# A change to a kernel

A Trainium2 kernel in raw Bass. Each change is traced through the code before it is run; then its result is given, and at the end why.

## The inputs

From the reference program:

~~~python
D_MODEL = 1024
BATCH = 1
SEQ = 256
DEPTH = 2
HGRN_HEADS = 4
HGRN_HEAD_DIM = 128
HGRN_WIDTH = HGRN_HEADS * HGRN_HEAD_DIM
HGRN_CHUNK = 64
SB_HEADS = 8
SB_HEAD_DIM = 64
SB_WIDTH = SB_HEADS * SB_HEAD_DIM
SB_BLOCK = 128
FFN_DIM = 3584
N_EXPERTS = 8
TOP_K = 2
RMS_EPS = 1e-6
IN_WIDTH = 4 * HGRN_WIDTH + 3 * SB_WIDTH + 2 * D_MODEL
GRID_W = 64
CTX_LEN = 256
HEAD_DIM = 64
MIX_WIDTH = D_MODEL
GROUP_WIDTH = MIX_WIDTH // 2
N_Q_HEADS = GROUP_WIDTH // HEAD_DIM
N_KV_HEADS = N_Q_HEADS // 4
KV_WIDTH = N_KV_HEADS * HEAD_DIM
HYENA_WIDTH = GROUP_WIDTH
HYENA_ORDER = 2
HYENA_SHORT_CONV = 3
HYENA_EMB = 33
HYENA_HIDDEN = 64
HYENA_DECAY_TARGET = 1e-2
HYENA_SHORT_DECAY_PCT = 0.3
HYENA_LONG_DECAY_PCT = 1.5
Q_BLOCK = 128
WINDOW = 128
NA_ROWS = 8
NA_COLS = 16
ROPE_THETA = 10000.0
EPS = 1e-6
NEG_INF = -1e30
N_EVEN = (DEPTH + 1) // 2
N_ODD = DEPTH // 2
EVEN_SPLITS = (GROUP_WIDTH, KV_WIDTH, KV_WIDTH, (HYENA_ORDER + 1) * HYENA_WIDTH, GROUP_WIDTH, HYENA_WIDTH)
def setup_inputs(seed=0):
    out = dict(first_inputs(seed))
    for name, value in second_inputs(seed + 1).items():
        if name != "x":
            out[name + "_2"] = value
    return out
def setup_inputs(seed=0):
    import zlib
    import numpy as np
    out = dict(_drawn_inputs(seed))
    spreads = {}
    factors = {'hgrn_lb_logits': 2.962,
     'hgrn_out_norm': 2.982,
     'glob_q_norm_2': 8.0,
     'glob_k_norm_2': 8.0,
     'hy_conv_b_2': 2.693,
     'win_q_norm_2': 8.0,
     'win_k_norm_2': 8.0,
     'win_sink_2': 8.0,
     'nat_q_norm_2': 8.0,
     'nat_k_norm_2': 8.0,
     'nat_rpb_2': 38.292}
    for name, (base, spread) in spreads.items():
        noise = np.random.default_rng([zlib.crc32(name.encode()), seed]).standard_normal(out[name].shape)
        drawn = base * np.exp(spread * noise) if base else spread * noise
        out[name] = jnp.asarray(drawn.astype(out[name].dtype))
    for name, factor in factors.items():
        out[name] = (out[name] * factor).astype(out[name].dtype)
    return out
~~~

## The kernel

This version passes the check below. Parts that the changes do not touch are left out, as marked.

~~~python
from contextlib import ExitStack
import numpy as np
# ... lines 3 to 8 stand in the diff
ALU = mybir.AluOpType
AX = mybir.AxisListType
P = 128
D = 1024
KD = D // P
S = 256
F = 3584
# ... lines 16 to 21 stand in the diff
IN1 = 22
IN2 = 13
ADA = 12
OUTP = 4
FSTEP = F // 256
FFN = 3 * FSTEP
LAYER1 = IN1 + OUTP + OUTP
BLOCK1 = LAYER1 + FFN + LAYER1 + E * FFN
# ... lines 30 to 33 left out
C_Q, C_K, C_V, C_HU, C_G, C_HG = 0, 4, 5, 6, 18, 22
# ... lines 35 to 43 left out
def constants():
# ... lines 45 to 48 left out
    c[:, K_1024:K_1024 + P] = 1.0 / D
# ... lines 50 to 90 left out
def two_blocks(nc, panels, x_in, ctx_in, consts_in, small_in, dft_in, decay_in, pos_in, w1_in, w2_in, w3_in,
               skip_in, rpb_in, out):
    stack = ExitStack()
    with stack:
        def sb(name, words, parts=P, dt=F32):
            return stack.enter_context(nc.sbuf_tensor(name, [parts, words], dt))
        sems = {}
        def sem(name):
            if name not in sems:
                sems[name] = stack.enter_context(nc.semaphore(name))
            return sems[name]
        seen = {}
        def nth(eng, name, k=1):
            key = (eng.engine, name)
            seen[key] = seen.get(key, 0) + k
            return seen[key]
# ... lines 107 to 115 stand in the diff
        rstd = sb("rstd", 512)
        ada = sb("ada", 48)
        ada_a = sb("ada_a", 16)
        cond = sb("cond", 16)
        lbs = sb("lbs", 32)
        stat = sb("stat", 16)
# ... lines 122 to 127 stand in the diff
        c3 = cT[:, :].rearrange("p (k n) -> p k n", k=KD)
        ones1 = cst[:, K_ONE:K_ONE + 1]
        eps1 = cst[:, K_EPS:K_EPS + 1]
        def K(at, n=P):
            return cst[:, at:at + n]
        def bank(b, n=1):
            return ps[:, b:b + n, :].rearrange("p b n -> p (b n)")
        def slot(p, a, b):
            s = p % RING
            return ring[:, s * PW + a:s * PW + b]
# ... lines 138 to 142 left out
        def attention_units(layer):
            us = []
            def gqa(c, half, qt, stream, kind):
                r = slice(half * 64, half * 64 + 64)
                first = 0 if stream == 0 else 2
                us.append(dict(
# ... lines 149 to 151 left out
                    v=lambda n: proj[:, C_V * 512 + (first + n) * P + half * 64:][:, 0:64],
# ... lines 153 to 155 left out
                    y=yT[r, c * 512 + stream * S + qt * P:][:, 0:P]))
            def neighbour(h, qt):
                half, c = h % 2, h // 2
                r = slice(half * 64, half * 64 + 64)
                us.append(dict(
# ... lines 161 to 165 left out
                    y=yT[r, (4 + c) * 512 + qt * P:][:, 0:P]))
# ... lines 167 to 183 left out
        def probs(i):
            return arena[:, 6144 + (i % 3) * 520:][:, 0:520]
        def probsT(i):
# ... lines 187 to 202 stand in the diff
                sp.dma_start(ring[:, s * PW:(s + 1) * PW], panels[bass.ds(p, 1), :, :].rearrange("a p n -> p (a n)")) \
                  .then_inc(LANDED[s], 16)
            sp.dma_start(xT[:, :], x_in).then_inc(sem("inputs_landed"), 16)
            sp.dma_start(sml[:, :], small_in).then_inc(sem("inputs_landed"), 16)
            sp.dma_start(cst[:, :], consts_in).then_inc(sem("inputs_landed"), 16)
            for s in range(RING):
                load(s, s)
            sp.dma_start(cT[:, :], ctx_in).then_inc(sem("context_landed"), 16)
            full = PANELS // RING
            with sp.Fori(1, full) as r:
                for s in range(RING):
                    sp.wait_ge(DONE, r * RING + (s - RING + 1))
                    load(r * RING + s, s)
            for p in range(full * RING, PANELS):
                sp.wait_ge(DONE, p - RING + 1)
                load(p, p % RING)
        @block.tensor
        def _(pe):
            at = [0]
            def mm(o, w, m, start, stop, skip=False):
                return nc.tensor.matmul(o, w, m, start=start, stop=stop, skip_group_check=skip)
            def landed(p, rounds=0):
                pe.wait_ge(LANDED[p % RING], 16 * (p // RING + 1) + rounds * 16)
            def take():
                p = at[0]
                at[0] += 1
                landed(p)
                return p
            def panel_T(p, b, n, rhs):
                for m in range(2):
                    o = bank(b)[:, m * 256:m * 256 + n] if n <= 256 else bank(b + m)
                    for k in range(KD):
                        last = mm(o, slot(p, k * 256 + m * P, k * 256 + (m + 1) * P), rhs(k), k == 0, k == KD - 1)
                return last
            def norm(streams=1):
                pe.wait_ge(sem("squares_ready"), nth(pe, "squares_ready"))
                for s in range(streams):
                    for k in range(KD):
                        last = mm(bank(0)[:, s * S:(s + 1) * S], K(K_1024), h3[:, k, s * S:(s + 1) * S],
                                  k == 0, k == KD - 1)
                last.then_inc(sem("mean_square_ready"), 1)
            def project1():
                pe.wait_ge(sem("h_ready"), nth(pe, "h_ready", KD))
                for p in range(IN1):
# ... lines 247 to 250 left out
                    if p < 18:
                        last = panel_T(q, p % 8, S, lambda k: h3[:, k, 0:S])
                    else:
                        for tb in range(2):
                            for k in range(KD):
                                last = mm(bank(p % 8)[:, tb * S:(tb + 1) * S], h3[:, k, tb * P:(tb + 1) * P],
                                          slot(q, k * 256, (k + 1) * 256), k == 0, k == KD - 1)
                    last.then_inc(DONE, 1)
# ... lines 259 to 299 left out
            def stick():
                pe.wait_ge(sem("hgrn_done"), nth(pe, "hgrn_done"))
                for g in range(2):
                    L = arena[:, g * 3072:g * 3072 + 1536]
                    W = arena[:, g * 3072 + 1536:(g + 1) * 3072]
# ... lines 305 to 323 left out
                    for i in range(4):
# ... lines 325 to 327 left out
                        w = W[:, i * 384:(i + 1) * 384]
# ... lines 329 to 331 left out
            def mix_out():
                pe.wait_ge(sem("o_a_ready"), nth(pe, "o_a_ready"))
                pe.wait_ge(sem("o_b_ready"), nth(pe, "o_b_ready", 2))
                for j in range(2):
                    for br in range(2):
                        q = take()
                        for m in range(4):
                            o = bank(4 * j + 2 * br + m // 2)[:, (m % 2) * S:(m % 2 + 1) * S]
                            for k in range(4):
                                last = mm(o, slot(q, k * 512 + m * P, k * 512 + (m + 1) * P),
                                          y3[:, 4 * br + k, 0:S], k == 0, k == 3)
                        last.then_inc(DONE, 1)
                pe.wait_ge(sem("mixed_ready"), nth(pe, "mixed_ready", 2))
                for j in range(OUTP):
                    panel_T(take(), j, S, lambda k: h3[:, k, 0:S]).then_inc(DONE, 1)
            def ffn(p0, e=0):
                hb = [arena[:, 1024:1536], arena[:, 1536:2048]]
                def up(p, f, r):
                    for j in range(2):
                        landed(p + j, r)
                        panel_T(p + j, 2 * j + f % 2, S, lambda k: h3[:, k, 0:S]).then_inc(DONE, 1)
                def down(p, f, r, count):
                    landed(p, r)
                    pe.wait_ge(sem("hidden_ready"), count)
                    for k in range(2):
                        for m in range(KD):
                            last = mm(bank(4 + m // 2)[:, (m % 2) * S:(m % 2 + 1) * S],
# ... lines 359 to 365 stand in the diff
                for b in range(4):
# ... lines 367 to 378 stand in the diff
                    for k in range(KD):
                        last = mm(bank(1)[:, tb * 8:tb * 8 + 8], h3[:, k, tb * P:(tb + 1) * P],
                                  sml[:, S_ROUT + k * 8:S_ROUT + k * 8 + 8], k == 0, k == KD - 1)
                last.then_inc(sem("logits_ready"), 1)
                for j in range(4):
# ... lines 384 to 386 left out
                    for c in range(4):
                        last = nc.tensor.transpose(bank(j)[:, c * P:(c + 1) * P],
                                                   h3[:, half * 4 + c, tb * P:(tb + 1) * P], K(K_ID))
# ... lines 390 to 405 left out
                last.then_inc(sem("slot_weights_ready"), 1)
# ... lines 407 to 409 left out
            def scatter(e, count):
                for j in range(4):
                    if j >= 2:
                        pe.wait_ge(sem("rows_added"), count + (j - 1))
                    for m in range(2):
                        c = 2 * j + m
                        last = mm(bank(6 + j % 2)[:, m * S:(m + 1) * S], yS[:, c * P:(c + 1) * P],
                                  G[:, bass.ds(e * S, S)], True, True)
# ... lines 418 to 444 stand in the diff
                        for tb in range(2):
                            last = mm(bank(2 + half)[:, c * P:(c + 1) * P],
                                      hN[:, tb * D + (half * 4 + c) * P:][:, 0:P],
                                      SEL[:, bass.ds(e * S + tb * P, P)], tb == 0, tb == 1)
# ... lines 449 to 476 stand in the diff
                project1()
                hgrn()
                stick()
                mix_out()
# ... lines 481 to 489 stand in the diff
                    many = pe.value_load(crowded[0:1, 0:1], min_val=0, max_val=1)
                    with pe.If(many == 1):
                        with pe.Fori(0, E) as e:
                            ffn(at[0], e)
                    with pe.Else():
                        with pe.Fori(0, E) as e:
                            compact_expert(at[0], e)
                        pe.wait_ge(sem("rows_copied"), E + 1)
                        scatter(E, 4 * E)
                    at[0] += E * FFN
            norm()
            def hyena_filters():
                h1 = proj[0:64, 2304:2560]
                h2 = proj[0:64, 2560:2816]
                pe.wait_ge(sem("filter_tables_landed"), nth(pe, "filter_tables_landed", 16 * 7))
# ... lines 505 to 531 left out
            def adaln():
                if at[0] == BLOCK1:
# ... lines 534 to 536 left out
                for p in range(ADA):
                    q = take()
                    for k in range(KD):
                        last = mm(bank(1 + p // 2)[0:2, (p % 2) * 256:(p % 2 + 1) * 256], cond[:, 2 * k:2 * k + 2],
                                  slot(q, k * 256, (k + 1) * 256), k == 0, k == KD - 1)
                    last.then_inc(DONE, 1)
# ... lines 543 to 547 left out
            def project2(layer):
                pe.wait_ge(sem("h_mod_ready"), nth(pe, "h_mod_ready", 2 * KD))
                for p in range(IN2):
# ... lines 551 to 556 left out
                    if layer == 1 and p in (7, 8):
                        for tb in range(4):
                            for k in range(KD):
                                last = mm(bank(b, 2)[:, tb * S:(tb + 1) * S], h3[:, k, tb * P:(tb + 1) * P],
                                          slot(q, k * 256, (k + 1) * 256), k == 0, k == KD - 1)
                    elif p == 2:
                        for k in range(KD):
                            mm(bank(b), slot(q, k * 256, k * 256 + P), h3[:, k, :], k == 0, k == KD - 1)
                        for tb in range(4):
                            for k in range(KD):
                                last = mm(bank(b + 1)[:, tb * P:(tb + 1) * P], h3[:, k, tb * P:(tb + 1) * P],
                                          slot(q, k * 256 + P, (k + 1) * 256), k == 0, k == KD - 1)
                    else:
                        for m in range(2):
                            for k in range(KD):
                                last = mm(bank(b + m)[:, 0:n], slot(q, k * 256 + m * P, k * 256 + (m + 1) * P),
                                          h3[:, k, 0:n], k == 0, k == KD - 1)
                    last.then_inc(DONE, 1)
# ... lines 575 to 673 left out
            def out2(layer):
                n = 512 if layer == 0 else S
                pe.wait_ge(sem("y2_ready"), nth(pe, "y2_ready"))
                for j in range(OUTP):
# ... lines 678 to 682 left out
                    last.then_inc(DONE, 1)
# ... lines 684 to 695 left out
        def _(act):
# ... lines 697 to 701 left out
            def f(o, i, fn, **kw):
                return nc.scalar.activation(o, i, fn, **kw)
            panel = [0]
            def multiplied(k):
                panel[0] += k
                act.wait_ge(DONE, panel[0])
            def norm(first=False, streams=1):
                if first:
# ... lines 710 to 712 left out
                if streams == 2:
                    act.wait_ge(sem("context_landed"), 16)
                    step(f(h3[:, :, 0:S], x3, ACT.Square))
                    f(h3[:, :, S:512], c3, ACT.Square).then_inc(sem("squares_ready"), 1)
                else:
                    f(h3[:, :, 0:S], x3, ACT.Square).then_inc(sem("squares_ready"), 1)
# ... lines 719 to 721 left out
            def project1():
                for p in range(0, IN1, 2):
                    multiplied(1)
                    o = proj[:, p * 512:(p + 1) * 512]
                    f(o, bank(p % 8), ACT.Copy, scale=0.125 if p * 2 in (SQ, SQ + 2) else 1.0) \
                        .then_inc(sem("proj_even_copied"), 1)
                    panel[0] += 1
            def hgrn(layer):
# ... lines 730 to 734 left out
                step(f(q, proj[:, HQ * S:(HQ + 4) * S], ACT.Silu))
                f(proj[:, HOG * S:(HOG + 4) * S], proj[:, HOG * S:(HOG + 4) * S], ACT.Silu) \
# ... lines 737 to 757 left out
                f(arena[:, 8192:8704], bank(4), ACT.Copy).then_inc(sem("cross_copied"), 1)
# ... lines 759 to 763 left out
            def stick():
                for g in range(2):
                    L = arena[:, g * 3072:g * 3072 + 1536]
                    W = arena[:, g * 3072 + 1536:(g + 1) * 3072]
# ... lines 768 to 772 left out
                    f(W, W, ACT.Exp).then_inc(sem("stick_exp_ready"), 1)
                    act.wait_ge(sem("stick_o_ready"), nth(act, "stick_o_ready"))
                    for c in range(2):
                        ins = f(y3[:, 4 + 2 * g + c, 0:S], bank(4 + g)[:, c * S:(c + 1) * S], ACT.Copy)
# ... lines 777 to 779 left out
            def ffn(p0, e=0):
                sg = [arena[:, 0:512], arena[:, 512:1024]]
                def silu(p, f_, more):
                    act.wait_ge(DONE, more + (p + 1))
                    f(sg[f_ % 2], bank(f_ % 2), ACT.Silu).then_inc(sem("gate_silu_ready"), 1)
                silu(p0, 0, e * FFN)
                with act.Fori(0, FSTEP // 2 - 1) as i:
# ... lines 787 to 812 stand in the diff
                norm(first=layer == 0)
                project1()
                hgrn(layer)
                stick()
# ... lines 817 to 823 stand in the diff
                    for tb in range(2):
                        ins = f(rt[:, 16 + 8 * tb:24 + 8 * tb], rt[:, 8 * tb:8 * tb + 8], ACT.Exp,
                                bias=rt[:, 34 + tb:35 + tb])
# ... lines 827 to 839 stand in the diff
                    f(G[:, S:], bank(4, 4), ACT.Copy).then_inc(sem("slot_weights_copied"), 1)
                    act.wait_ge(sem("crowded_ready"), nth(act, "crowded_ready"))
                    many = act.value_load(crowded[0:1, 0:1], min_val=0, max_val=1)
                    with act.If(many == 1):
                        with act.Fori(0, E) as e:
                            ffn(panel[0], e)
                    with act.Else():
                        with act.Fori(0, E) as e:
                            compact_expert(panel[0], e)
# ... lines 849 to 854 stand in the diff
                for _ in range(2):
                    act.wait_ge(sem("filter_phase_ready"), nth(act, "filter_phase_ready"))
                    src = proj[0:64, 2944:3200]
                    dst = proj[0:64, 2304:2560] if _ == 0 else proj[0:64, 2560:2816]
                    f(dst, src, ACT.Sin).then_inc(sem("filter_hidden_ready"), 1)
# ... lines 860 to 864 left out
            def project2(layer):
                for p in range(IN2):
# ... lines 867 to 874 left out
                    f(o, i, ACT.Copy).then_inc(sem("pair_copied"), 1)
            def qk_norm(layer):
# ... lines 877 to 893 left out
                f(gates, gates, ACT.Silu).then_inc(sem("y_gates_ready"), 1)
            def hyena():
                nat = proj[:, (C_HU + 4) * 512:(C_HU + 12) * 512]
                for j in range(8):
                    act.wait_ge(sem("natural_ready"), nth(act, "natural_ready"))
                    f(nat[:, j * 512:(j + 1) * 512], bank(j % 2), ACT.Copy).then_inc(sem("natural_copied"), 1)
            def attend(layer):
                us = attention_units(layer)
                n = len(us)
                def turned_copy(j):
# ... lines 904 to 907 left out
                    f(probsT(j)[:, 0:kk], bank(2 + j % 2)[:, 0:kk], ACT.Copy).then_inc(sem("probsT_ready"), 1)
                for i in range(n + 2):
                    if i < n:
# ... lines 911 to 914 left out
                        if u["kind"] != "plain":
# ... lines 916 to 918 left out
                            f(scores_sb(i)[:, S:512], bank(6 + i % 2)[:, 0:S], ACT.Copy, scale=0.125) \
# ... lines 920 to 939 left out
            for layer in range(2):
                panel[0] += ADA
                if layer == 1:
                    act.wait_ge(sem("y2_ready"), nth(act, "y2_ready"))
                    for h in range(8):
                        for r in range(4):
                            src = bass.AP(rpb_in.tensor, h * 465 + (7 - r) * 31 + 15 - 63, [[1, 64], [31, 4], [1, 64]])
                            dst = arena[(r % 2) * 64:(r % 2) * 64 + 64, (h * 2 + r // 2) * S:(h * 2 + r // 2 + 1) * S]
                            act.dma_start(dst.rearrange("p (a b) -> p a b", a=4), src) \
                               .then_inc(sem("position_bias_landed"), 16)
                act.wait_ge(DONE, panel[0])
                f(arena[0:2, 6144:9216], ps[0:2, 1:7, :].rearrange("p b n -> p (b n)"), ACT.Copy) \
# ... lines 952 to 963 left out
        def _(pool):
            pool.memset(zrow[:, :], 0.0).then_inc(sem("accumulators_free"), 1)
# ... lines 966 to 978 left out
            for o in range(2):
# ... lines 980 to 986 left out
                pool.tensor_tensor(hm, a[:, :, 0, :], a[:, :, 1, :], ALU.subtract).then_inc(sem("taps_combined"), 1)
        @block.vector
        def _(dve):
# ... lines 990 to 995 left out
            panel = [0]
            def multiplied(k):
                panel[0] += k
                dve.wait_ge(DONE, panel[0])
            def signal(ins, name):
                ins.then_inc(sem(name), 1)
                made[name] = made.get(name, 0) + 1
                dve.wait_ge(sem(name), made[name])
            made = {}
# ... lines 1005 to 1026 left out
            def hgrn(layer):
# ... lines 1028 to 1042 left out
                if layer == 0:
                    signal(V.tensor_tensor(e0, lf, z, ALU.subtract), "key_exponent_ready")
                else:
                    step(V.scalar_tensor_tensor(lbs[:, 8:12], lbs[:, 0:4], 0.0, lbs[:, 4:8], ALU.min, ALU.subtract))
                    step(V.tensor_tensor(lbs[:, 12:16], lbs[:, 8:12], lbs[:, 0:4], ALU.subtract))
                    rest = lbs[:, 12:16].unsqueeze(2).to_broadcast([P, 4, S])
                    step(V.tensor_tensor(e0, lf, z, ALU.subtract))
                    signal(V.tensor_tensor(heads(e0), heads(e0), rest, ALU.add), "key_exponent_ready")
                    less = lbs[:, 0:4].unsqueeze(2).to_broadcast([P, 4, S])
                    step(V.tensor_tensor(heads(lf), heads(lf), less, ALU.subtract))
# ... lines 1053 to 1073 left out
                for lv in range(8):
# ... lines 1075 to 1078 left out
                    signal(V.tensor_tensor(v(E[lv % 2]), v(b), v(b)[:, :, B - 1:B].to_broadcast([P, 512 // B, 2 * B]),
                                           ALU.subtract), "level_exponent_ready")
# ... lines 1081 to 1106 left out
            def stick():
                strict = K(K_STRICT).unsqueeze(1).to_broadcast([P, 4, P])
                for g in range(2):
                    L = arena[:, g * 3072:g * 3072 + 1536]
                    W = arena[:, g * 3072 + 1536:(g + 1) * 3072]
# ... lines 1112 to 1119 left out
                    signal(V.tensor_scalar(v(W), z, 0.0, None, ALU.min), "stick_exponent_ready")
                    dve.wait_ge(sem("stick_exp_ready"), nth(dve, "stick_exp_ready"))
                    step(V.tensor_tensor(v(W)[:, :, 0:P], v(W)[:, :, 0:P], strict, ALU.mult))
                    signal(V.tensor_tensor(v(W)[:, :, S:384], v(W)[:, :, S:384], strict, ALU.mult),
                           "stick_weights_ready")
            def mix_out():
                dve.wait_ge(sem("gates_ready"), nth(dve, "gates_ready"))
                for j in range(2):
# ... lines 1128 to 1133 left out
                    signal(V.tensor_tensor(h3[:, 4 * j:4 * j + 4, 0:S], v(ga), v(gb), ALU.add), "mixed_ready")
# ... lines 1135 to 1142 left out
            def ffn(p0, e=0):
                sg = [arena[:, 0:512], arena[:, 512:1024]]
                hb = [arena[:, 1024:1536], arena[:, 1536:2048]]
                def gated(p, f, more, count):
# ... lines 1147 to 1160 stand in the diff
                project1()
                hgrn(layer)
                stick()
# ... lines 1164 to 1172 stand in the diff
                        if j < 3:
                            step(ins)
                        else:
                            signal(ins, "x_done")
                    made["accumulators_free"] = 1
                    announce("accumulators_free")
# ... lines 1179 to 1184 left out
            for tb in range(2):
# ... lines 1186 to 1188 left out
                more = rt[:, 64:128].rearrange("p (a b) -> p a b", a=8)
                tie = rt[:, 128:192].rearrange("p (a b) -> p a b", a=8)
                low = K(K_LOW, 64).rearrange("p (a b) -> p a b", a=8)
                step(V.tensor_tensor(more, other, own, ALU.is_gt))
                step(V.tensor_tensor(tie, other, own, ALU.is_equal))
                step(V.tensor_tensor(tie, tie, low, ALU.mult))
                step(V.tensor_tensor(more, more, tie, ALU.add))
                step(V.tensor_reduce(rt[:, 40 + 8 * tb:48 + 8 * tb], more, AX.X, ALU.add))
# ... lines 1197 to 1225 left out
            for tb in range(2):
                step(V.tensor_tensor(sel4[:, :, tb, :], K(K_IOTA).unsqueeze(1).to_broadcast([P, 8, P]),
                                     place[:, 8 * tb:8 * tb + 8].unsqueeze(2).to_broadcast([P, 8, P]), ALU.is_equal))
# ... lines 1229 to 1253 stand in the diff
                    o = xT[:, j * 512:(j + 1) * 512]
                    V.tensor_tensor(o, o, bank(6 + j % 2), ALU.add).then_inc(sem("rows_added"), 1)
                dve.wait_ge(sem("rows_added"), count + 4)
            def dense_expert(e):
                ffn(panel[0], e)
# ... lines 1259 to 1264 left out
                announce("accumulators_free")
# ... lines 1266 to 1268 left out
            with dve.If(many == 1):
                with dve.Fori(0, E) as e:
                    dense_expert(e)
            with dve.Else():
                with dve.Fori(0, E) as e:
                    compact_expert(panel[0], e)
                add_rows(4 * E)
            panel[0] += E * FFN
# ... lines 1277 to 1279 left out
            def hyena_filters():
                dve.wait_ge(sem("filter_tables_landed"), nth(dve, "filter_tables_landed", 16 * 7))
                arg = proj[0:64, 2944:3200]
                turn = proj[0:64, 3200:3456]
                for n in range(2):
# ... lines 1285 to 1287 left out
                    step(V.tensor_scalar(turn, arg, 1.0 / (2 * PI), None, ALU.mult))
                    step(V.tensor_scalar(turn, turn, 12582912.0, None, ALU.add))
                    step(V.tensor_scalar(turn, turn, 12582912.0, None, ALU.subtract))
                    for part in (6.28125, 0.0019350051879882812, 3.019916050561733e-07):
                        step(V.scalar_tensor_tensor(arg, turn, -part, arg, ALU.mult, ALU.add))
# ... lines 1293 to 1312 left out
            def modulate(layer):
                dve.wait_ge(sem("context_landed"), 16)
                panel[0] += ADA
# ... lines 1316 to 1326 left out
                for k in range(KD):
                    for s, src in enumerate((x3, c3)):
                        o = h3[:, k, s * S:(s + 1) * S]
                        step(V.scalar_tensor_tensor(o, src[:, k, :], ada_a[:, 2 * k + s:2 * k + s + 1],
# ... lines 1331 to 1349 left out
            def hyena():
                dve.wait_ge(sem("y_gates_ready"), nth(dve, "y_gates_ready"))
                for j in range(12):
                    src = proj[:, (C_HU + j) * 512:(C_HU + j + 1) * 512].rearrange("p (s t) -> p s t", s=2)
                    dst = hT[:, j * 512:(j + 1) * 512] if j < 8 else proj[:, (C_HU + j - 8) * 512:(C_HU + j - 7) * 512]
# ... lines 1355 to 1464 left out
def kernel(**inputs):
# ... lines 1466 to 1469 left out
    at = 0
# ... lines 1471 to 1530 left out
    arrays = dict(
        panels=panels, x=tokens(a["x"]), ctx=tokens(a["ctx_2"]), consts=constants(), small=small, dft=dft_tables(),
        decay=decay_table(), position=position_table(), w1=a["hy_w1_2"][0], w2=a["hy_w2_2"][0], w3=a["hy_w3_2"][0],
        skip=a["hy_skip_2"].reshape(1024), rpb=a["nat_rpb_2"][0, :, :, ::-1].reshape(-1))
# ... lines 1535 to 1541 left out
~~~

## The check

Each version is built for the chip and then run in the instruction-level simulator with its race detector on. The run must end, and the outputs must be finite and agree with the reference within bounds. A version can fail by a data race, a semaphore race, a deadlock, NaN or inf, wrong values, a read of memory that it has not written, or a refusal by the build. The simulator fills memory that was never written with NaN and refuses most reads of bytes that still belong to an earlier tile. The race detector takes semaphore waits and drains, with what follows from them, as order. Queue order serves between TensorE's matmuls and transposes, except in the row-tile case below; on another engine it does not order a compute instruction's write after an earlier compute instruction's read, whatever the distance. It also counts as data races, when nothing orders them, two engines on one PSUM bank and 32-partition quadrant, reads included; two matmuls from different row tiles of one tiling mode into one bank and quadrant; and two Pool instructions in which different Q7 cores both read or both write the same 16 partitions, the cores being counted from each operand's start partition. A wait on an engine's compute instruction covers its earlier compute instructions. Most reads of SBUF or PSUM bytes last written under another tensor's name are refused, padding included.

## Change 1, to the kernel above

~~~diff
--- before.py
+++ after.py
@@ -3,6 +3,7 @@
 import concourse.bass as bass
 from concourse import mybir
 F32 = mybir.dt.float32
+F32R = mybir.dt.float32r
 BF16 = mybir.dt.bfloat16
 I32 = mybir.dt.int32
 ACT = mybir.ActivationFunctionType
@@ -16,6 +17,7 @@
 E = 8
 PW = 2048
 RING = 6
+SPLIT = 3
 EPS = 1e-6
 PI = float(np.pi)
 SLOTS = 128
@@ -107,9 +109,13 @@
         ring = sb("ring", RING * PW)
         xT = sb("xT", KD * S)
         cT = sb("cT", KD * S)
+        at_hT = nc.sbuf_base
         hT = sb("hT", KD * 512)
+        at_proj = nc.sbuf_base
         proj = sb("proj", 26 * 512)
+        at_yT = nc.sbuf_base
         yT = sb("yT", KD * 512)
+        at_arena = nc.sbuf_base
         arena = sb("arena", 9728)
         cst = sb("cst", K_N)
         sml = sb("sml", S_N)
@@ -122,6 +128,16 @@
         rt = sb("rt", 400)
         zrow = sb("zrow", 640, dt=BF16)
         ps = stack.enter_context(nc.psum_tensor("ps", [P, 8, 512], F32))
+        def over(name, at, first, words):
+            return nc.alloc_sbuf_tensor_at(name, [P, words], F32R, offset=at + 4 * first)
+        W_high = over("W_high", at_proj, 0, SPLIT * PW)
+        W_low = over("W_low", at_proj, SPLIT * PW, SPLIT * PW)
+        h_high = over("h_high", at_yT, 0, KD * S)
+        h_low = over("h_low", at_yT, KD * S, KD * S)
+        xe_high = over("xe_high", at_hT, 0, KD * P)
+        xe_low = over("xe_low", at_hT, KD * P, KD * P)
+        hid_high = over("hid_high", at_arena, 2048, 1024)
+        hid_low = over("hid_low", at_arena, 3072, 1024)
         h3 = hT[:, :].rearrange("p (k n) -> p k n", k=KD)
         y3 = yT[:, :].rearrange("p (k n) -> p k n", k=KD)
         x3 = xT[:, :].rearrange("p (k n) -> p k n", k=KD)
@@ -187,16 +203,18 @@
             return arena[:, 7704 + (i % 2) * 512:][:, 0:512]
         def scores_sb(i):
             return arena[:, 4096 + (i % 2) * 520:4096 + (i % 2) * 520 + 520]
-        hN = proj[:, 4096:6144]
-        xeT = proj[:, 6144:7168]
-        yS = proj[:, 7168:8192]
-        G = proj[:, 9216:11520]
+        hN = yT[:, 0:2048]
+        yS = yT[:, 2048:3072]
+        G = arena[:, 6144:8448]
         SEL = arena[:, 4096:6144]
         SELW = arena[:, 6144:8192]
         crowded = stack.enter_context(nc.sbuf_tensor("crowded", [1, 1], I32))
         block = stack.enter_context(nc.Block())
         LANDED = [sem(f"panel_landed_{s}") for s in range(RING)]
         DONE = sem("panels_multiplied")
+        def split(t, p, a, b):
+            s = p % SPLIT
+            return t[:, s * PW + a:s * PW + b]
         @block.sync
         def _(sp):
             def load(p, s):
@@ -359,7 +377,6 @@
                                       slot(p, k * D + m * P, k * D + (m + 1) * P),
                                       hb[f % 2][:, k * S:(k + 1) * S], False, True, True)
                     last.then_inc(DONE, 1)
-                h0 = hid[0]
                 er = e * (FFN // RING)
                 up(p0, 0, er)
                 pe.wait_ge(sem("accumulators_free"), e + accs[0])
@@ -367,12 +384,54 @@
                     mm(bank(4 + b), zrow[:, 0:P], zrow[:, P:640], True, False, True)
                 with pe.Fori(0, FSTEP // 2 - 1) as i:
                     up(p0 + 2, 1, er + i)
-                    down(p0 + 4, 0, er + i, e * FSTEP + i * 2 + (h0 + 1))
+                    down(p0 + 4, 0, er + i, e * FSTEP + i * 2 + 1)
                     up(p0 + 5, 0, er + i)
-                    down(p0 + 7, 1, er + i, e * FSTEP + i * 2 + (h0 + 2))
+                    down(p0 + 7, 1, er + i, e * FSTEP + i * 2 + 2)
                 up(p0 + 38, 1, er)
-                down(p0 + 40, 0, er, e * FSTEP + (h0 + FSTEP - 1))
-                down(p0 + 41, 1, er, e * FSTEP + (h0 + FSTEP))
+                down(p0 + 40, 0, er, e * FSTEP + (FSTEP - 1))
+                down(p0 + 41, 1, er, e * FSTEP + FSTEP)
+            def mm3(o, w, m, start, stop, skip=False):
+                mm(o, w[0], m[0], start, False, skip)
+                mm(o, w[0], m[1], False, False, skip)
+                return mm(o, w[1], m[0], False, stop, skip)
+            def W(p, a, b):
+                return split(W_high, p, a, b), split(W_low, p, a, b)
+            def dense_layer(p0):
+                def up(p, b, count):
+                    pe.wait_ge(sem("panel_split"), count)
+                    for m in range(2):
+                        for k in range(KD):
+                            last = mm3(bank(b)[:, m * S:(m + 1) * S], W(p, k * 256 + m * P, k * 256 + (m + 1) * P),
+                                       (h_high[:, k * S:(k + 1) * S], h_low[:, k * S:(k + 1) * S]),
+                                       k == 0, k == KD - 1)
+                    last.then_inc(DONE, 1)
+                def down(p, f, count, hidden):
+                    pe.wait_ge(sem("panel_split"), count)
+                    pe.wait_ge(sem("hidden_split"), hidden)
+                    for k in range(2):
+                        a = (f % 2) * 512 + k * S
+                        for m in range(KD):
+                            last = mm3(bank(4 + m // 2)[:, (m % 2) * S:(m % 2 + 1) * S],
+                                       W(p, k * D + m * P, k * D + (m + 1) * P),
+                                       (hid_high[:, a:a + S], hid_low[:, a:a + S]), False, True, True)
+                    last.then_inc(DONE, 1)
+                pe.wait_ge(sem("h_split"), nth(pe, "h_split", KD))
+                up(p0, 0, 1)
+                up(p0 + 1, 2, 2)
+                pe.wait_ge(sem("accumulators_free"), 1)
+                for b in range(4):
+                    mm(bank(4 + b), zrow[:, 0:P], zrow[:, P:640], True, False, True)
+                with pe.Fori(0, FSTEP // 2 - 1) as i:
+                    up(p0 + 2, 1, i * 6 + 3)
+                    up(p0 + 3, 3, i * 6 + 4)
+                    down(p0 + 4, 0, i * 6 + 5, i * 2 + 1)
+                    up(p0 + 5, 0, i * 6 + 6)
+                    up(p0 + 6, 2, i * 6 + 7)
+                    down(p0 + 7, 1, i * 6 + 8, i * 2 + 2)
+                up(p0 + 38, 1, 39)
+                up(p0 + 39, 3, 40)
+                down(p0 + 40, 0, 41, FSTEP - 1)
+                down(p0 + 41, 1, 42, FSTEP)
             def router():
                 pe.wait_ge(sem("h_ready"), nth(pe, "h_ready", KD))
                 for tb in range(2):
@@ -418,27 +477,28 @@
                     last.then_inc(sem("rows_spread"), 1)
             def compact_expert(p0, e):
                 hd = [arena[:, 1024:1280], arena[:, 1536:1792]]
-                hT2 = [arena[:, 1280:1536], arena[:, 1792:2048]]
-                er = e * (FFN // RING)
-                def up(p, b, r):
-                    landed(p, r)
+                e1 = e * FFN + FFN
+                f1 = e * FSTEP + FSTEP
+                def up(p, b, count):
+                    pe.wait_ge(sem("panel_split"), count)
                     for k in range(KD):
-                        last = mm(bank(b)[:, 0:S], xeT[:, k * P:(k + 1) * P], slot(p, k * 256, (k + 1) * 256),
-                                  k == 0, k == KD - 1)
+                        last = mm3(bank(b)[:, 0:S], (xe_high[:, k * P:(k + 1) * P], xe_low[:, k * P:(k + 1) * P]),
+                                   W(p, k * 256, (k + 1) * 256), k == 0, k == KD - 1)
                     last.then_inc(DONE, 1)
                 def turn(f, count):
-                    pe.wait_ge(sem("c_hidden_ready"), count)
+                    pe.wait_ge(sem("hidden_made"), count)
                     for k in range(2):
                         last = nc.tensor.transpose(bank(6)[:, k * P:(k + 1) * P], hd[f % 2][:, k * P:(k + 1) * P],
                                                    K(K_ID))
-                    last.then_inc(sem("c_hidden_turned"), 1)
-                def down(p, f, r, count):
-                    landed(p, r)
-                    pe.wait_ge(sem("c_hidden_copied"), count)
+                    last.then_inc(sem("hidden_turned"), 1)
+                def down(p, f, count, hidden):
+                    pe.wait_ge(sem("panel_split"), count)
+                    pe.wait_ge(sem("hidden_split"), hidden)
                     for k in range(2):
+                        a = (f % 2) * 512 + k * P
                         for n in range(2):
-                            last = mm(bank(4 + n), hT2[f % 2][:, k * P:(k + 1) * P],
-                                      slot(p, k * D + n * 512, k * D + (n + 1) * 512), False, True, True)
+                            last = mm3(bank(4 + n), (hid_high[:, a:a + P], hid_low[:, a:a + P]),
+                                       W(p, k * D + n * 512, k * D + (n + 1) * 512), False, True, True)
                     last.then_inc(DONE, 1)
                 for half in range(2):
                     for c in range(4):
@@ -449,28 +509,29 @@
                 last.then_inc(sem("tokens_gathered"), 1)
                 pe.wait_ge(sem("rows_copied"), e + 1)
                 scatter(e, e * 4)
-                pe.wait_ge(sem("tokens_copied"), e * 2 + 2)
-                up(p0, 0, er)
+                pe.wait_ge(sem("tokens_split"), e + 1)
+                up(p0, 0, e1 + 1)
                 for b in range(2):
                     mm(bank(4 + b), zrow[:, 0:P], zrow[:, P:640], True, False, True)
                 pe.wait_ge(sem("rows_added"), e * 4 + 4)
-                up(p0 + 1, 2, er)
+                up(p0 + 1, 2, e1 + 2)
                 with pe.Fori(0, FSTEP // 2 - 1) as i:
-                    up(p0 + 2, 1, er + i)
-                    turn(0, e * FSTEP + i * 2 + 1)
-                    up(p0 + 3, 3, er + i)
-                    down(p0 + 4, 0, er + i, e * FSTEP + i * 2 + 1)
-                    up(p0 + 5, 0, er + i)
-                    turn(1, e * FSTEP + i * 2 + 2)
-                    up(p0 + 6, 2, er + i)
-                    down(p0 + 7, 1, er + i, e * FSTEP + i * 2 + 2)
-                up(p0 + 38, 1, er)
-                turn(0, e * FSTEP + (FSTEP - 1))
-                up(p0 + 39, 3, er)
-                down(p0 + 40, 0, er, e * FSTEP + (FSTEP - 1))
-                turn(1, e * FSTEP + FSTEP)
-                down(p0 + 41, 1, er, e * FSTEP + FSTEP)
-            hid, accs = [0], [1]
+                    s, h = e1 + i * 6, f1 + i * 2
+                    up(p0 + 2, 1, s + 3)
+                    turn(0, h + 1)
+                    up(p0 + 3, 3, s + 4)
+                    down(p0 + 4, 0, s + 5, h + 1)
+                    up(p0 + 5, 0, s + 6)
+                    turn(1, h + 2)
+                    up(p0 + 6, 2, s + 7)
+                    down(p0 + 7, 1, s + 8, h + 2)
+                up(p0 + 38, 1, e1 + 39)
+                turn(0, f1 + (FSTEP - 1))
+                up(p0 + 39, 3, e1 + 40)
+                down(p0 + 40, 0, e1 + 41, f1 + (FSTEP - 1))
+                turn(1, f1 + FSTEP)
+                down(p0 + 41, 1, e1 + 42, f1 + FSTEP)
+            accs = [1]
             pe.wait_ge(sem("inputs_landed"), 48)
             for layer in range(2):
                 norm()
@@ -481,9 +542,8 @@
                 norm()
                 if layer == 0:
                     pe.wait_ge(sem("h_ready"), nth(pe, "h_ready", KD))
-                    ffn(at[0])
+                    dense_layer(at[0])
                     at[0] += FFN
-                    hid[0] += FSTEP
                     accs[0] += 2
                 else:
                     router()
@@ -787,26 +847,48 @@
                     silu(p0 + 2, 1, e * FFN + i * 6)
                     silu(p0 + 5, 0, e * FFN + i * 6)
                 silu(p0 + 38, 1, e * FFN)
-            def compact_expert(p0, e):
-                sg = [arena[:, 0:256], arena[:, 512:768]]
-                hT2 = [arena[:, 1280:1536], arena[:, 1792:2048]]
+            def high_part(p, before, rounds):
+                act.wait_ge(LANDED[p % RING], rounds * 16 + 16 * (p // RING + 1))
+                act.wait_ge(DONE, before + (p - 2))
+                f(split(W_high, p, 0, PW), ring[:, (p % RING) * PW:(p % RING + 1) * PW], ACT.Copy) \
+                    .then_inc(sem("panel_high"), 1)
+            def silu_and_high(p0, e, before, n, src, made):
+                sg = [arena[:, 0:n], arena[:, 512:512 + n]]
+                eF, eR = e * FFN, e * (FFN // RING)
                 def silu(p, f_, more):
                     act.wait_ge(DONE, more + (p + 1))
-                    f(sg[f_ % 2], bank(f_ % 2)[:, 0:S], ACT.Silu).then_inc(sem("c_gate_silu_ready"), 1)
-                def copy(f_, count):
-                    act.wait_ge(sem("c_hidden_turned"), count)
-                    f(hT2[f_ % 2], bank(6)[:, 0:S], ACT.Copy).then_inc(sem("c_hidden_copied"), 1)
+                    f(sg[f_ % 2], bank(f_ % 2)[:, 0:n], ACT.Silu).then_inc(sem("gate_activated"), 1)
+                def hidden(f_, count):
+                    act.wait_ge(sem(made), count)
+                    a = (f_ % 2) * 512
+                    f(hid_high[:, a:a + n], src(f_), ACT.Copy).then_inc(sem("hidden_high"), 1)
+                silu(p0, 0, eF)
+                for p in range(2, 5):
+                    high_part(p0 + p, eF, eR)
+                with act.Fori(0, FSTEP // 2 - 1) as i:
+                    for j in range(1, 3):
+                        silu(p0 + 3 * j - 1, j, eF + i * 6)
+                        hidden(j - 1, before + i * 2 + j)
+                        for p in range(3 * j + 2, 3 * j + 5):
+                            high_part(p0 + p, eF + i * 6, eR + i)
+                silu(p0 + 38, 1, eF)
+                hidden(0, before + (FSTEP - 1))
+                high_part(p0 + 41, eF, eR)
+                hidden(1, before + FSTEP)
+            def dense_layer(p0):
+                high_part(p0, 0, 0)
+                for k in range(KD):
+                    act.wait_ge(sem("h_ready"), nth(act, "h_ready", 1 if k else KD + 1))
+                    f(h_high[:, k * S:(k + 1) * S], h3[:, k, 0:S], ACT.Copy).then_inc(sem("h_high_ready"), 1)
+                high_part(p0 + 1, 0, 0)
+                hb = [arena[:, 1024:1536], arena[:, 1536:2048]]
+                silu_and_high(p0, 0, 0, 512, lambda f_: hb[f_ % 2], "hidden_made")
+            def compact_expert(p0, e):
+                high_part(p0, e * FFN, e * (FFN // RING))
                 act.wait_ge(sem("tokens_gathered"), e + 1)
-                f(xeT[:, 0:512], bank(2), ACT.Copy).then_inc(sem("tokens_copied"), 1)
-                silu(p0, 0, e * FFN)
-                with act.Fori(0, FSTEP // 2 - 1) as i:
-                    silu(p0 + 2, 1, e * FFN + i * 6)
-                    copy(0, e * FSTEP + i * 2 + 1)
-                    silu(p0 + 5, 0, e * FFN + i * 6)
-                    copy(1, e * FSTEP + i * 2 + 2)
-                silu(p0 + 38, 1, e * FFN)
-                copy(0, e * FSTEP + (FSTEP - 1))
-                copy(1, e * FSTEP + FSTEP)
+                f(xe_high[:, :], bank(2, 2), ACT.Copy).then_inc(sem("tokens_high"), 1)
+                high_part(p0 + 1, e * FFN, e * (FFN // RING))
+                silu_and_high(p0, e, e * FSTEP + FSTEP, 256, lambda f_: bank(6)[:, 0:S], "hidden_turned")
                 act.wait_ge(DONE, e * FFN + (p0 + FFN))
                 f(yS, bank(4, 2), ACT.Copy).then_inc(sem("rows_copied"), 1)
             for layer in range(2):
@@ -817,7 +899,7 @@
                 panel[0] += 2 * OUTP
                 norm()
                 if layer == 0:
-                    ffn(panel[0])
+                    dense_layer(panel[0])
                     panel[0] += FFN
                 else:
                     act.wait_ge(sem("router_max_ready"), nth(act, "router_max_ready"))
@@ -827,13 +909,6 @@
                         if tb == 0:
                             step(ins)
                     ins.then_inc(sem("router_exp_ready"), 1)
-                    act.dma_start(proj[0:64, 0:2048], w3_in).then_inc(sem("filter_tables_landed"), 16)
-                    act.dma_start(proj[0:33, 2048:2304], pos_in).then_inc(sem("filter_tables_landed"), 16)
-                    act.dma_start(proj[0:33, 2816:2880], w1_in).then_inc(sem("filter_tables_landed"), 16)
-                    act.dma_start(proj[0:64, 2880:2944], w2_in).then_inc(sem("filter_tables_landed"), 16)
-                    act.dma_start(proj[:, 8192:9216], decay_in).then_inc(sem("filter_tables_landed"), 16)
-                    act.dma_start(proj[:, 11776:12800], skip_in.partition_broadcast(P)) \
-                       .then_inc(sem("filter_tables_landed"), 16)
                     act.wait_ge(sem("h_turned"), nth(act, "h_turned"))
                     f(hN, bank(0, 4), ACT.Copy).then_inc(sem("h_tokens_copied"), 1)
                     act.wait_ge(sem("slot_weights_ready"), nth(act, "slot_weights_ready"))
@@ -849,6 +924,13 @@
                     panel[0] += E * FFN
             norm()
             act.wait_ge(sem("combine_free"), nth(act, "combine_free"))
+            act.dma_start(proj[0:64, 0:2048], w3_in).then_inc(sem("filter_tables_landed"), 16)
+            act.dma_start(proj[0:33, 2048:2304], pos_in).then_inc(sem("filter_tables_landed"), 16)
+            act.dma_start(proj[0:33, 2816:2880], w1_in).then_inc(sem("filter_tables_landed"), 16)
+            act.dma_start(proj[0:64, 2880:2944], w2_in).then_inc(sem("filter_tables_landed"), 16)
+            act.dma_start(proj[:, 8192:9216], decay_in).then_inc(sem("filter_tables_landed"), 16)
+            act.dma_start(proj[:, 11776:12800], skip_in.partition_broadcast(P)) \
+               .then_inc(sem("filter_tables_landed"), 16)
             act.dma_start(arena[:, 4096:6144], dft_in).then_inc(sem("filter_tables_landed"), 16)
             f(cond[:, :], sml[:, S_COND:S_COND + 16], ACT.Silu).then_inc(sem("cond_ready"), 1)
             def hyena_filters():
@@ -1147,14 +1229,55 @@
                     dve.wait_ge(DONE, more + (p + 2))
                     dve.wait_ge(sem("gate_silu_ready"), count)
                     V.tensor_tensor(hb[f % 2], sg[f % 2], bank(2 + f % 2), ALU.mult).then_inc(sem("hidden_ready"), 1)
-                h0 = hid[0]
-                gated(p0, 0, e * FFN, e * FSTEP + (h0 + 1))
+                gated(p0, 0, e * FFN, e * FSTEP + 1)
                 with dve.Fori(0, FSTEP // 2 - 1) as i:
-                    gated(p0 + 2, 1, e * FFN + i * 6, e * FSTEP + i * 2 + (h0 + 2))
-                    gated(p0 + 5, 0, e * FFN + i * 6, e * FSTEP + i * 2 + (h0 + 3))
-                gated(p0 + 38, 1, e * FFN, e * FSTEP + (h0 + FSTEP))
+                    gated(p0 + 2, 1, e * FFN + i * 6, e * FSTEP + i * 2 + 2)
+                    gated(p0 + 5, 0, e * FFN + i * 6, e * FSTEP + i * 2 + 3)
+                gated(p0 + 38, 1, e * FFN, e * FSTEP + FSTEP)
                 dve.wait_ge(DONE, e * FFN + (p0 + FFN))
-            hid = [0]
+            def low_part(p, count):
+                dve.wait_ge(sem("panel_high"), count)
+                s = p % SPLIT
+                V.tensor_tensor(split(W_low, p, 0, PW), ring[:, (p % RING) * PW:(p % RING + 1) * PW],
+                                proj[:, s * PW:(s + 1) * PW], ALU.subtract).then_inc(sem("panel_split"), 1)
+            def hidden_and_low(p0, more, first, before, n, src):
+                sg = [arena[:, 0:n], arena[:, 512:512 + n]]
+                hb = [arena[:, 1024:1024 + n], arena[:, 1536:1536 + n]]
+                def hidden(p, f, more, count):
+                    dve.wait_ge(DONE, more + (p + 2))
+                    dve.wait_ge(sem("gate_activated"), count)
+                    V.tensor_tensor(hb[f % 2], sg[f % 2], bank(2 + f % 2)[:, 0:n], ALU.mult) \
+                        .then_inc(sem("hidden_made"), 1)
+                def hidden_low(f, count):
+                    dve.wait_ge(sem("hidden_high"), count)
+                    a = (f % 2) * 512
+                    V.tensor_tensor(hid_low[:, a:a + n], src(f), arena[:, 2048 + a:2048 + a + n], ALU.subtract) \
+                        .then_inc(sem("hidden_split"), 1)
+                low_part(p0 + 2, first + 3)
+                hidden(p0, 0, more, before + 1)
+                low_part(p0 + 3, first + 4)
+                low_part(p0 + 4, first + 5)
+                with dve.Fori(0, FSTEP // 2 - 1) as i:
+                    for j in range(1, 3):
+                        hidden_low(j - 1, before + i * 2 + j)
+                        low_part(p0 + 3 * j + 2, first + i * 6 + (3 * j + 3))
+                        hidden(p0 + 3 * j - 1, j, more + i * 6, before + i * 2 + (j + 1))
+                        low_part(p0 + 3 * j + 3, first + i * 6 + (3 * j + 4))
+                        low_part(p0 + 3 * j + 4, first + i * 6 + (3 * j + 5))
+                hidden_low(0, before + (FSTEP - 1))
+                low_part(p0 + 41, first + 42)
+                hidden(p0 + 38, 1, more, before + FSTEP)
+                hidden_low(1, before + FSTEP)
+            def dense_layer(p0):
+                low_part(p0, 1)
+                for k in range(KD):
+                    dve.wait_ge(sem("h_high_ready"), nth(dve, "h_high_ready"))
+                    V.tensor_tensor(h_low[:, k * S:(k + 1) * S], h3[:, k, 0:S], yT[:, k * S:(k + 1) * S],
+                                    ALU.subtract).then_inc(sem("h_split"), 1)
+                low_part(p0 + 1, 2)
+                hb = [arena[:, 1024:1536], arena[:, 1536:2048]]
+                hidden_and_low(p0, 0, 0, 0, 512, lambda f: hb[f % 2])
+                dve.wait_ge(DONE, p0 + FFN)
             dve.wait_ge(sem("inputs_landed"), 48)
             for layer in range(2):
                 norm(S_MIX + layer * KD)
@@ -1164,9 +1287,8 @@
                 mix_out()
                 norm(S_FFN + layer * KD)
                 if layer == 0:
-                    ffn(panel[0])
+                    dense_layer(panel[0])
                     panel[0] += FFN
-                    hid[0] += FSTEP
                     for j in range(4):
                         o = xT[:, j * 512:(j + 1) * 512]
                         ins = V.tensor_tensor(o, o, bank(4 + j), ALU.add)
@@ -1229,25 +1351,19 @@
                 step(V.tensor_tensor(selw4[:, :, tb, :], sel4[:, :, tb, :],
                                      rt[:, 200 + 8 * tb:208 + 8 * tb].unsqueeze(2).to_broadcast([P, 8, P]), ALU.mult))
             announce("weighted_selection_ready")
+            dve.wait_ge(sem("slot_weights_ready"), nth(dve, "slot_weights_ready"))
             step(V.memset(G[:, 0:S], 0.0))
             signal(V.memset(yS, 0.0), "rows_copied")
             announce("accumulators_free")
             def compact_expert(p0, e):
-                sg = [arena[:, 0:256], arena[:, 512:768]]
-                hd = [arena[:, 1024:1280], arena[:, 1536:1792]]
-                def gated(p, f, more, count):
-                    dve.wait_ge(DONE, more + (p + 2))
-                    dve.wait_ge(sem("c_gate_silu_ready"), count)
-                    V.tensor_tensor(hd[f % 2], sg[f % 2], bank(2 + f % 2)[:, 0:S], ALU.mult) \
-                        .then_inc(sem("c_hidden_ready"), 1)
-                dve.wait_ge(sem("tokens_gathered"), e + 1)
-                V.tensor_copy(xeT[:, 512:1024], bank(3)).then_inc(sem("tokens_copied"), 1)
+                first = e * FFN + FFN
+                low_part(p0, first + 1)
+                dve.wait_ge(sem("tokens_high"), e + 1)
+                V.tensor_tensor(xe_low[:, :], bank(2, 2), hT[:, 0:KD * P], ALU.subtract) \
+                    .then_inc(sem("tokens_split"), 1)
                 add_rows(e * 4)
-                gated(p0, 0, e * FFN, e * FSTEP + 1)
-                with dve.Fori(0, FSTEP // 2 - 1) as i:
-                    gated(p0 + 2, 1, e * FFN + i * 6, e * FSTEP + i * 2 + 2)
-                    gated(p0 + 5, 0, e * FFN + i * 6, e * FSTEP + i * 2 + 3)
-                gated(p0 + 38, 1, e * FFN, e * FSTEP + FSTEP)
+                low_part(p0 + 1, first + 2)
+                hidden_and_low(p0, e * FFN, first, e * FSTEP + FSTEP, 256, lambda f: bank(6)[:, 0:S])
             def add_rows(count):
                 for j in range(4):
                     dve.wait_ge(sem("rows_spread"), count + (j + 1))
~~~

### Trace

1. Hunks in order.
 - `F32R` and `SPLIT = 3` are added.
 - `at_hT`, `at_proj`, `at_yT` and `at_arena` record base addresses.
 - `over` lays eight F32R tensors on existing bytes: `W_high`/`W_low` on `proj`, `h_high`/`h_low` on `yT`, `xe_high`/`xe_low` on `hT`, `hid_high`/`hid_low` on `arena`.
 - `hN` and `yS` move to `yT`; `G` moves to `arena[:, 6144:8448]`, over `SELW`; `xeT` goes.
 - TensorE: `ffn` loses `hid`; `mm3` and `dense_layer` are new; `compact_expert` waits on `panel_split`, `tokens_split`, `hidden_split`.
 - ScalarE: `high_part`, `silu_and_high`, `dense_layer`, `compact_expert`; six table DMAs move after `combine_free`.
 - VectorE: `low_part`, `hidden_and_low`, `dense_layer`, `compact_expert`; the `G` memset waits on `slot_weights_ready`.

2. Extents of the overlays. `W_high` takes 3*2048 = 6144 words of `proj` and `W_low` words 6144 to 12288, inside 26*512 = 13312. `h_high` and `h_low` take 2048 words each of `yT`'s 4096. `xe_*` take 2*1024 of `hT`'s 4096. `hid_*` take `arena` 2048 to 4096. No new space is reserved, and no overlay runs past its host.

3. Can a split slot be overwritten while TensorE still reads it? The dense panels start at `p0` = 22+4+4 = 30. `high_part(30)` waits `DONE >= 28` and writes slot 0. For panel 33, slot 0 again, the wait is `DONE >= 31`, which says panel 30 is multiplied. A middle trip, i = 3, panel `p0+8`: the wait is 18 + 36 = 54 plus 30 - 28 + ..., that is `i*6 + (p-2)` = 18+36 = 54, and the panel is 56, so panels up to 53 are done; slot 56%3 was last panel 53. `p0 + 41` = 71 waits 69. The loop stride 6 and `FFN` = 42 are multiples of 3 and 6, so static slots stay right. `W_low` follows `panel_high`, hence the same wait. This is ordered.

4. Can the ring be reloaded before the split reads it? The loader waits `DONE >= p - RING + 1`; TensorE raises `DONE` for a panel only after `panel_split`, which VectorE raises after reading the ring and after waiting on ScalarE's `panel_high`. Both readers are covered.

5. Do the counts meet? `low_part` increments once per panel. For the dense layer TensorE asks 1, 2, then i*6+3 to i*6+8, last trip i = 5 gives 33 to 38, then 39 to 42. VectorE produces panels 0, 1, 2, 3, 4, then per trip six more (5 to 10), 5+36 = 41, then panel 41: 42 in all. `hidden_made` reaches 1 + 12 + 1 = 14 = `FSTEP`; `hidden_high` and `hidden_split` likewise 12 + 2. For experts, `first = e*FFN + FFN` and `before = e*FSTEP + FSTEP` carry on from 42 and 14. Only one engine increments each of these, so no semaphore is shared by racing increments.

6. Deadlock in the first trip? Panel 32 needs `DONE >= 30`; panels 33 and 34 need 31 and 32. TensorE does 30, 31 from splits 1, 2; then 32, 33. ScalarE next does `silu(32)` after `DONE >= 33`, then `hidden(0)` after `hidden_made` 1. VectorE made that after `DONE >= 32` and `gate_activated` 1. `hidden_low(0)` raises `hidden_split` 1 and TensorE's `down(34)` proceeds. High part 35 waits `DONE >= 33`, 36 waits 34, 37 waits 35, which is panel 34, fed. No cycle. The tail runs the same way: panel 71 needs `DONE >= 69`, fed by panel 68 with split 39 already raised.

7. PSUM banks. Does `up(p0+5, 0)` write bank 0 while `silu(p0, 0)` reads it? It waits split 6, and panel 35's high part follows `silu` on ScalarE. Bank 2: `up(p0+6, 2)` waits split 7, which VectorE raises after `hidden(p0)`. Experts' bank 6: `turn(1)` waits `hidden_made`, which VectorE raises after `hidden_low(0)`, itself after `hidden_high`. Banks 2 and 3 of the gathered tokens: VectorE reads after `tokens_high`, so the two readers never overlap, and `up(p0+1, 2)` waits after `tokens_split`. All these accesses are ordered by bank, as the Trainium skill's PSUM page requires.

8. Write after read on VectorE: `hb[0]` is read by `hidden_low(0)` and rewritten by `hidden(p0+5)`. Between them VectorE waits `DONE >= p0+7`; TensorE passed `down(p0+4)`, which waited on `hidden_split`. That chain closes it.

9. `G` over `SELW`: both writers, ScalarE's copy and VectorE's memset, now wait for `slot_weights_ready`, raised by the last matmul reading `SELW`. The moved DMAs wait `combine_free`, so they cannot land in `W_*` during the experts; the body raising it is left out. `h_ready` on ScalarE counts KD+1 = 9 up to 16, the second norm's eight increments.

10. Operands. `mm3` gets F32R on both sides; the zeroing matmuls keep BF16 on both. VectorE has at most one PSUM input per instruction. `hi*hi + hi*lo + lo*hi` is a sound sum; `start` goes only to the first matmul of each group, and `skip` is passed to the accumulating ones. Nothing here is visibly illegal.

11. Under which name is each byte read? TensorE reads `W_high`, `W_low`, `h_high` and the rest under the names that wrote them. VectorE does not. ScalarE writes `f(split(W_high, p, 0, PW), ...)`, and `low_part` reads `proj[:, s * PW:(s + 1) * PW]`. For panel 30, s = 0: `proj` words 0 to 2048 were last written as `W_high`, and they are read as `proj`. Does some line write them again as `proj` between? `low_part` waits only `panel_high`, so the last writer is always `W_high`. The check refuses most reads of bytes last written under another tensor's name.

12. The pattern recurs. `h_low` subtracts `yT[:, k * S:(k + 1) * S]`, last written as `h_high`. `hidden_low` subtracts `arena[:, 2048 + a:2048 + a + n]`, written as `hid_high`. `xe_low` subtracts `hT[:, 0:KD * P]`, written as `xe_high`. The addresses hold exactly the wanted values, so arithmetic would be right; only the ownership is wrong. Other reuses are clean: `hN` and `yS` are written and read through `yT`, `G` through `arena`.

13. Weighing. Ordering, counts, banks and slots close. The remaining fault is the cross-name read, met on every schedule at the first `low_part(p0, 1)` of layer 0, before any expert runs. The residual doubt is whether the builder's placed tensors count as a separate name; the check's wording gives no exception. The forecast is a refused read of another tensor's bytes.

Verdict before the run: it reads memory that it has not written, or goes out of bounds (chance of passing: 27 in 100).

### Result

The version read memory that it had not written, or went out of bounds.

~~~text
RuntimeError: Attempt to read data for sbuf tensor proj (id: 10) accessed memory that's potentially conflicting with
  - W_high_49 (line 132, 
~~~

## Trying a fix

Steps 11 and 12 found this fault. The message, cut after "line 132,", names proj (id: 10) as the tensor read and W_high_49 as the conflicting one. A repair reads through the writer's name, also for `h_high`, `hid_high` and `xe_high`; renaming the writers would lose the F32R operands.

~~~diff
--- before.py
+++ after.py
@@ -1238,7 +1238,6 @@
             def low_part(p, count):
                 dve.wait_ge(sem("panel_high"), count)
-                s = p % SPLIT
                 V.tensor_tensor(split(W_low, p, 0, PW), ring[:, (p % RING) * PW:(p % RING + 1) * PW],
-                                proj[:, s * PW:(s + 1) * PW], ALU.subtract).then_inc(sem("panel_split"), 1)
+                                split(W_high, p, 0, PW), ALU.subtract).then_inc(sem("panel_split"), 1)
             def hidden_and_low(p0, more, first, before, n, src):
                 sg = [arena[:, 0:n], arena[:, 512:512 + n]]
@@ -1252,5 +1251,5 @@
                     dve.wait_ge(sem("hidden_high"), count)
                     a = (f % 2) * 512
-                    V.tensor_tensor(hid_low[:, a:a + n], src(f), arena[:, 2048 + a:2048 + a + n], ALU.subtract) \
+                    V.tensor_tensor(hid_low[:, a:a + n], src(f), hid_high[:, a:a + n], ALU.subtract) \
                         .then_inc(sem("hidden_split"), 1)
                 low_part(p0 + 2, first + 3)
@@ -1273,5 +1272,5 @@
                 for k in range(KD):
                     dve.wait_ge(sem("h_high_ready"), nth(dve, "h_high_ready"))
-                    V.tensor_tensor(h_low[:, k * S:(k + 1) * S], h3[:, k, 0:S], yT[:, k * S:(k + 1) * S],
+                    V.tensor_tensor(h_low[:, k * S:(k + 1) * S], h3[:, k, 0:S], h_high[:, k * S:(k + 1) * S],
                                     ALU.subtract).then_inc(sem("h_split"), 1)
                 low_part(p0 + 1, 2)
@@ -1360,5 +1359,5 @@
                 low_part(p0, first + 1)
                 dve.wait_ge(sem("tokens_high"), e + 1)
-                V.tensor_tensor(xe_low[:, :], bank(2, 2), hT[:, 0:KD * P], ALU.subtract) \
+                V.tensor_tensor(xe_low[:, :], bank(2, 2), xe_high[:, :], ALU.subtract) \
                     .then_inc(sem("tokens_split"), 1)
                 add_rows(e * 4)
~~~

All four subtractions now read the bytes under the name that ScalarE wrote, at the same addresses, so no count or extent moves. The new risk is an F32R input beside an F32 one on VectorE, which the build might refuse. A second one is a later cross-name read or race in left-out lines that the first stop hid. The printed waits all close, so passing is more likely than not. Chance of passing: 72 in 100.

The patched version deadlocked.

~~~text
DeadlockException: Deadlock detected!
simulate(): machine quiescent with 33 timeline(s) still parked — deadlock:
  core 0 I-2748: parked on DeviceAcquire { device: Engine { engine: PE, component: WAIT_STAGE }, role: OTHER, parts: DeviceParts { mask: 65535, mode: 0 } }
  core 0 I-2748: parked on SemWait { wait: SyncWait { sync_type: semaphore, id: 136, ant_name: Some("hidden_split"), wait_mode: sem_ge_reg, wait_value: None, wait_reg: Some("PE_tmp_2712") }, receive_overhead_ns: 29 }
  core 0 I-2749: parked on DeviceAcquire { device: Engine { engine: PE, component: WAIT_STAGE }, role: OTHER, parts: DeviceParts { mask: 65535, mode: 0 } }
  core 0 I-2750: parked on DeviceAcquire { device: Engine { engine: PE, component: WAIT_STAGE }, role: OTHER, parts: DeviceParts { mask: 65535, mode: 0 } }
[cut]
~~~

### A second try, on top of the first

The run shows the first fault gone: no cross-name read is reported, and a deadlock that it hid now appears. The message, cut after four parked entries, has PE instruction I-2748 parked on `hidden_split` with a count held in a register, as in a loop. The dense layer raises `hidden_made`, `hidden_high` and `hidden_split` to 14 each, but never `hidden_turned`. Only `turn` in TensorE's `compact_expert` raises that one, to 1 first. ScalarE's `silu_and_high` call there passes `e * FSTEP + FSTEP`, so `hidden(0)` waits for 15. VectorE's `hidden_low` then lacks `hidden_high` 15, and `down(p0 + 4)` lacks `hidden_split` 15. The repair must start the `hidden_turned` count from zero. In `silu_and_high`, `before` serves only that wait, so changing the argument suffices; the other counts rightly carry the 14.

~~~diff
--- before.py
+++ after.py
@@ -889,5 +889,5 @@
                 f(xe_high[:, :], bank(2, 2), ACT.Copy).then_inc(sem("tokens_high"), 1)
                 high_part(p0 + 1, e * FFN, e * (FFN // RING))
-                silu_and_high(p0, e, e * FSTEP + FSTEP, 256, lambda f_: bank(6)[:, 0:S], "hidden_turned")
+                silu_and_high(p0, e, e * FSTEP, 256, lambda f_: bank(6)[:, 0:S], "hidden_turned")
                 act.wait_ge(DONE, e * FFN + (p0 + FFN))
                 f(yS, bank(4, 2), ACT.Copy).then_inc(sem("rows_copied"), 1)
~~~

For expert 0 the waits become 1 to 14, and TensorE makes 14 turns per expert, so each expert continues at e * 14. After `turn(0)`, ScalarE raises `hidden_high` 15, VectorE raises `hidden_split` 15, and `down(p0 + 4)` proceeds; the tail meets the same way. Bank 6 stays ordered through `hidden_made`. The remaining risk is a fault in the experts or in the left-out second half that no run has reached yet. Chance of passing: 82 in 100.

The patched version passed the check.

The pass confirms both repairs together for the check; the patched version was not run on a chip. The patch cures the name fault for the check and the hang in the program, adds no order and gives up no part of the change. The first forecast's "The printed waits all close" was false, as the wait on `hidden_turned` shows. The message is cut after four parked entries, which name three instructions.

## Why change 1 failed

Two rules decide. The check refuses most reads of bytes last written under another tensor's name. Before the change these lines had no overlays: TensorE read panels through `slot`, tokens through `xeT` and hidden values through `arena`, the names that wrote them. The repair keeps addresses, order and values, so it satisfies the name rule rather than moves data. By the code, this first fault would not harm a chip: the read is ordered by `panel_high` and fetches the intended bytes (not run).

The second fault is a real one. A wait for at least a count is met only by increments of that same semaphore, so a base carried over from other semaphores must not be applied to one that did not count along. Before the change, ScalarE's `copy` waited for `e * FSTEP + i * 2 + 1` on `c_hidden_turned`, which started at zero with the experts. By the code, the carried base would hang a chip too in the uncrowded branch (not run).

On a chip. Only the checker objects to the name fault; by the code and the pages no harm to the result on a chip follows from it (not run).

The trace in hindsight. Step 11 decided the first result, and step 12 listed the sibling reads. One sentence of step 5 is false where ScalarE's `before` is counted against `hidden_turned`: "For experts, `first = e*FFN + FFN` and `before = e*FSTEP + FSTEP` carry on from 42 and 14." It holds for the semaphores that the dense layer also raises. The patched version gives ScalarE `e * FSTEP` instead. Step 13's "Ordering, counts, banks and slots close" falls with it, and the deadlock in the first try's run shows that. Step 9 rested partly on a left-out `combine_free` body. The first result settles step 13's doubt: a tensor placed at an offset counts as a separate name.

To carry over. When tensors are overlaid on existing buffers, check that each read uses the name that last wrote the bytes. When a shared helper takes a semaphore name and a base count, check that base against that semaphore's own increments.
